# A change to a kernel

A Trainium2 kernel in Tile. Each change is traced through the code before it is run; then its result is given, and at the end why.

## The inputs

From the reference program:

~~~python
D_MODEL = 2048
BATCH = 1
SEQ = 256
DEPTH = 1
MEM_LEN = 256
ATT_HEADS = 8
HEAD_DIM = 128
ATT_WIDTH = ATT_HEADS * HEAD_DIM
IDX_HEADS = 16
IDX_DIM = 64
TOPK_MAX = 256
Q_BLOCK = 128
POOL_WINDOWS = (2, 4, 8, 16)
N_POOL = len(POOL_WINDOWS)
POOL_GROUP = 128
POOL_WIDTH = N_POOL * POOL_GROUP
MEM_HEADS = 4
MEM_WIDTH = MEM_HEADS * HEAD_DIM
N_BRANCH = 3
D_FF = 5632
ALPHA = (2 * DEPTH) ** 0.25
BETA = (8 * DEPTH) ** -0.25
LN_EPS = 1e-5
SPLIT_SIZES = (ATT_WIDTH, ATT_WIDTH, ATT_WIDTH, IDX_HEADS * IDX_DIM, IDX_DIM, IDX_HEADS, POOL_WIDTH, MEM_WIDTH, N_BRANCH * D_MODEL)
SPLIT_IDX = tuple(int(v) for v in np.cumsum(SPLIT_SIZES)[:-1])
D_IN = int(sum(SPLIT_SIZES))
kernel_name = "hybrid_dsa_pool_mem_macaron_deepnorm"
f32 = jnp.float32
_drawn_inputs = setup_inputs
def setup_inputs(seed: int = 0) -> dict:
    key = jax.random.key(seed)
    ks = jax.random.split(key, 21)
    L, D = DEPTH, D_MODEL
    def n(k, shape, scale):
        return jax.random.normal(k, shape, jnp.float32) * scale
    return {
        "x": n(ks[0], (BATCH, SEQ, D), 1.0),
        "mem": n(ks[1], (BATCH, MEM_LEN, D), 1.0),
        "w_ffn1_up": n(ks[2], (L, D, 2 * D_FF), D ** -0.5),
        "w_ffn1_down": n(ks[3], (L, D_FF, D), BETA * D_FF ** -0.5),
        "ln1_g": 1.0 + n(ks[4], (L, D), 0.02),
        "ln1_b": n(ks[5], (L, D), 0.02),
        "w_in": n(ks[6], (L, D, D_IN), D ** -0.5),
        "b_gate": n(ks[7], (L, N_BRANCH * D), 0.1),
        "w_mem_kv": n(ks[8], (L, D, 2 * MEM_WIDTH), D ** -0.5),
        "w_pool": n(ks[9], (L, N_POOL, POOL_GROUP, POOL_GROUP), POOL_GROUP ** -0.5),
        "pool_scale": 1.0 + n(ks[10], (L, POOL_WIDTH), 0.02),
        "w_br_att": n(ks[11], (L, ATT_WIDTH, D), ATT_WIDTH ** -0.5),
        "w_br_pool": n(ks[12], (L, POOL_WIDTH, D), POOL_WIDTH ** -0.5),
        "w_br_mem": n(ks[13], (L, MEM_WIDTH, D), MEM_WIDTH ** -0.5),
        "w_out": n(ks[14], (L, D, D), BETA * D ** -0.5),
        "ln2_g": 1.0 + n(ks[15], (L, D), 0.02),
        "ln2_b": n(ks[16], (L, D), 0.02),
        "w_ffn2_up": n(ks[17], (L, D, 2 * D_FF), D ** -0.5),
        "w_ffn2_down": n(ks[18], (L, D_FF, D), BETA * D_FF ** -0.5),
        "ln3_g": 1.0 + n(ks[19], (L, D), 0.02),
        "ln3_b": n(ks[20], (L, D), 0.02),
    }
def setup_inputs(seed=0):
    import zlib
    import numpy as np
    out = dict(_drawn_inputs(seed))
    spreads = {}
    factors = {'b_gate': 5.65,
     'pool_scale': 166.624,
     'ln2_g': 2.717,
     'ln2_b': 2.872,
     'ln3_g': 24.785,
     'ln3_b': 24.433,
     'mem': 4.005,
     'ln1_b': 3.775,
     'w_mem_kv': 3.942,
     'w_br_mem': 3.864,
     'w_br_att': 6.968}
    for name, (base, spread) in spreads.items():
        noise = np.random.default_rng([zlib.crc32(name.encode()), seed]).standard_normal(out[name].shape)
        drawn = base * np.exp(spread * noise) if base else spread * noise
        out[name] = __import__('jax').numpy.asarray(drawn.astype(out[name].dtype))
    for name, factor in factors.items():
        out[name] = (out[name] * factor).astype(out[name].dtype)
    return out
~~~

## The kernel

This version passes the check below.

~~~python
from contextlib import ExitStack
import numpy as np
import concourse.bass as bass
import concourse.tile as tile
from concourse import mybir
from concourse._compat import with_exitstack
F32 = mybir.dt.float32
F32R = mybir.dt.float32r
AF = mybir.ActivationFunctionType
ALU = mybir.AluOpType
AX = mybir.AxisListType
PSUM = bass.MemoryType.PSUM
DRAM = bass.MemoryType.DRAM
P = 128
SEQ = 256
D_MODEL = 2048
D_FF = 5632
KD = D_MODEL // P
KF = D_FF // P
NFF = D_FF // 512
ND = D_MODEL // 512
ATT_HEADS = 8
IDX_HEADS = 16
MEM_HEADS = 4
TOPK = 64
WINDOWS = (2, 4, 8, 16)
ALPHA = 2.0 ** 0.25
EPS = 1e-5
SCALE = P ** -0.5
BIG = 1e38
TAKEN = -3e38
W_CHUNKS = dict(q=(0, 1), k=(2, 3), v=(4, 5), qi=(6, 7), u=(8,), qm=(9,))
GL0 = 10
class Layer:
    def __init__(self, ctx, tc):
        self.tc, self.nc = tc, tc.nc
        pool = lambda name, **kw: ctx.enter_context(tc.tile_pool(name=name, bufs=1, **kw))
        self.sb = pool("sb")
        self.ps = pool("ps", space=PSUM)
        self.dram = pool("dram", space=DRAM)
        self.n = 0
    def tile(self, tag, shape, dt=F32, bufs=1):
        self.n += 1
        return self.sb.tile(shape, dt, name=f"{tag}_{self.n}", tag=tag, bufs=bufs)
    def page(self, dt=F32, tag="pg"):
        return self.tile(tag, [P, 1024], dt, 27 if tag == "pg" else 6)
    def pages(self, n, dt=F32R, tags=()):
        return [self.page(dt, tags[i] if i < len(tags) else "pg") for i in range(n)]
    def tmp(self, shape=(P, 512), dt=F32):
        return self.tile("tmp", list(shape), dt, 4)
    def acc(self):
        self.n += 1
        return self.ps.tile([P, 512], F32, name=f"acc_{self.n}", tag="acc", bufs=4)
    def tr(self):
        self.n += 1
        return self.ps.tile([P, 512], F32, name=f"tr_{self.n}", tag="tr", bufs=4)
    def split(self, h, l, src):
        self.nc.scalar.copy(h, src)
        self.nc.vector.tensor_sub(l, src, h.bitcast(F32))
    def split_scaled(self, h, l, src, scale):
        self.nc.scalar.activation(h, src, AF.Copy, scale=scale)
        self.nc.vector.scalar_tensor_tensor(l, src, scale, h.bitcast(F32), op0=ALU.mult, op1=ALU.subtract)
    def raw(self, shape=(P, 4, 512)):
        return self.tile("raw", list(shape), F32, 3)
    def load_w(self, src):
        raw = self.raw()
        self.nc.sync.dma_start(raw, src)
        out = []
        for i in range(2):
            h = self.tile("wh", [P, 2, 512], F32R, 4)
            l = self.tile("wl", [P, 2, 512], F32R, 4)
            self.split(h, l, raw[:, 2 * i:2 * i + 2, :])
            out.append((h, l))
        return out
    def gemm(self, act, w, groups, tail=0):
        nc = self.nc
        accs = [self.acc(), self.acc()]
        kts = 4 * groups
        def step(tt, kt, wh, wl):
            ah, al = act(kt, tt)
            for i, (a, b) in enumerate(((ah, wh), (ah, wl), (al, wh))):
                nc.tensor.matmul(accs[tt], lhsT=a, rhs=b, start=kt == 0 and i == 0, stop=kt == kts - 1 and i == 2)
        held = []
        for g in range(groups):
            ws = self.load_w(w[g])
            parts = [(4 * g + kk, ws[kk // 2][0][:, kk % 2, :], ws[kk // 2][1][:, kk % 2, :]) for kk in range(4)]
            if g >= groups - tail:
                held += parts
                continue
            for part in parts:
                for tt in range(2):
                    step(tt, *part)
        for tt in range(2):
            for part in held:
                step(tt, *part)
        return accs
    def act_pages(self, hp, lp):
        def act(kt, tt):
            s = slice((kt % 4) * 256 + tt * P, (kt % 4) * 256 + tt * P + P)
            return hp[kt // 4][:, s], lp[kt // 4][:, s]
        return act
    def transpose4(self, src):
        t = self.tr()
        for i in range(4):
            self.nc.tensor.transpose(t[:, i * P:(i + 1) * P], src[:, i * P:(i + 1) * P], self.ident)
        return t
    @staticmethod
    def part(page, tt):
        return page.rearrange("p (k t) -> p k t", k=4)[:, :, tt * P:(tt + 1) * P]
    def to_feature(self, src, hpage, lpage, tt, scale=None):
        t = self.transpose4(src).rearrange("p (k t) -> p k t", k=4)
        h, l = self.part(hpage, tt), self.part(lpage, tt)
        if scale is None:
            self.split(h, l, t)
        else:
            self.split_scaled(h, l, t, scale)
    def load_split_T(self, src, hp, lp):
        for i in range(2):
            raw = self.raw((P, 2, 1024))
            self.nc.sync.dma_start(raw, src[:, 8 * i:8 * i + 8, :].rearrange("p (a k) t -> p a (k t)", a=2))
            for j in range(2):
                self.split(hp[2 * i + j], lp[2 * i + j], raw[:, j, :])
    def ffn(self, xh, xl, w_up, w_down, resid, g, b, finish, before_last=None):
        nc = self.nc
        act = self.act_pages(xh, xl)
        hh, hl = [], []
        for j in range(NFF):
            a = self.gemm(act, w_up[j], 4)
            u = self.gemm(act, w_up[NFF + j], 4)
            ph, pl = self.page(F32R), self.page(F32R)
            for tt in range(2):
                t = self.tmp()
                nc.scalar.activation(t, a[tt], AF.Tanh, scale=0.5)
                nc.vector.scalar_tensor_tensor(t, t, 1.0, a[tt], op0=ALU.add, op1=ALU.mult)
                nc.vector.scalar_tensor_tensor(t, t, 0.25, u[tt], op0=ALU.mult, op1=ALU.mult)
                self.to_feature(t, ph, pl, tt)
            hh.append(ph)
            hl.append(pl)
        self.project_norm(self.act_pages(hh, hl), w_down, KF // 4, resid, g, b, finish, before_last)
    def project_norm(self, act, w, groups, resid, g, b, finish, before_last=None):
        nc = self.nc
        z = [self.page(tag="gt") for _ in range(ND)]
        gb = [self.page(tag="gt" if i < 2 else "pg") for i in range(ND)]
        stats = [self.tile("stats", [P, ND, 6], F32, 2) for _ in range(2)]
        for n in range(ND):
            s = slice(512 * n, 512 * n + 512)
            for tt in range(2):
                nc.gpsimd.dma_start(z[n][:, 512 * tt:512 * tt + 512], resid[tt * P:(tt + 1) * P, s])
            for i, v in enumerate((g, b)):
                nc.gpsimd.dma_start(gb[n][:, 512 * i:512 * i + 512],
                                    bass.AP(tensor=v.tensor, offset=v.offset + 512 * n, ap=[[0, P], [1, 512]]))
        for n in range(ND):
            if n == ND - 1 and before_last is not None:
                before_last()
            accs = self.gemm(act, w[n], groups, tail=2 if n == ND - 1 else 0)
            for tt in range(2):
                zz = z[n][:, 512 * tt:512 * tt + 512]
                nc.vector.scalar_tensor_tensor(zz, zz, ALPHA, accs[tt], op0=ALU.mult, op1=ALU.add)
                nc.vector.bn_stats(stats[tt][:, n, :], zz)
        sink = finish()
        for tt in range(2):
            with self.tc.high_priority():
                mv = self.tile("mv", [P, 8], F32, 2)
                nc.vector.bn_aggr(mv[:, 0:2], stats[tt])
                nc.vector.tensor_scalar(mv[:, 2:3], mv[:, 1:2], EPS, None, op0=ALU.add)
                nc.gpsimd.tensor_tensor(mv[:, 3:4], mv[:, 2:3], self.mhalf, op=ALU.pow)
                nc.vector.scalar_tensor_tensor(mv[:, 4:5], mv[:, 3:4], mv[:, 3:4], mv[:, 2:3],
                                               op0=ALU.mult, op1=ALU.mult)
                nc.vector.tensor_scalar(mv[:, 5:6], mv[:, 4:5], -0.5, 1.5, op0=ALU.mult, op1=ALU.add)
                nc.vector.tensor_mul(mv[:, 6:7], mv[:, 3:4], mv[:, 5:6])
                for n in range(ND):
                    zz = z[n][:, 512 * tt:512 * tt + 512]
                    nc.vector.scalar_tensor_tensor(zz, zz, mv[:, 0:1], gb[n][:, :512],
                                                   op0=ALU.subtract, op1=ALU.mult)
                    nc.vector.scalar_tensor_tensor(zz, zz, mv[:, 6:7], gb[n][:, 512:],
                                                   op0=ALU.mult, op1=ALU.add)
                    sink(tt, n, zz)
    def norm_to_feature(self, dram):
        def finish():
            hp = self.pages(ND)
            lp = self.pages(ND)
            self.out_pages = (hp, lp)
            def sink(tt, n, zz):
                self.to_feature(zz, hp[n], lp[n], tt)
                self.nc.gpsimd.dma_start(dram[tt * P:(tt + 1) * P, 512 * n:512 * n + 512], zz)
            return sink
        return finish
    def softmax(self, s, src, m):
        nc = self.nc
        st = self.tile("sm", [P, 4], F32, 4)
        nc.vector.tensor_reduce(st[:, 0:1], src, axis=AX.X, op=ALU.max, negate=True)
        nc.scalar.activation(s, src, AF.Exp, bias=st[:, 0:1], accum_out=st[:, 1:2])
        nc.vector.reciprocal(st[:, 2:3], st[:, 1:2])
        nc.vector.tensor_scalar(s, s, st[:, 2:3], None, op0=ALU.mult)
    def mm3(self, out, ah, al, bh, bl, start=True, stop=True):
        for i, (a, b) in enumerate(((ah, bh), (ah, bl), (al, bh))):
            self.nc.tensor.matmul(out, lhsT=a, rhs=b, start=start and i == 0, stop=stop and i == 2)
    def attend_heads(self, heads, qh, ql, kh, kl, vh, vl, oh, ol, base, causal, bias=None):
        nc = self.nc
        for i0 in range(0, heads, 2):
            o = self.tr()
            for i in (i0, i0 + 1):
                pt = self.tr()
                for tt in range(2):
                    m = P if causal and tt == 0 else 2 * P
                    qs = slice(i * 256 + tt * P, i * 256 + tt * P + P)
                    ks = slice(i * 256, i * 256 + m)
                    sc = self.tr()
                    self.mm3(sc[:, :m], qh[:, qs], ql[:, qs], kh[:, ks], kl[:, ks])
                    s = self.tile("s1", [P, 256], F32, 4)
                    if bias is not None:
                        dist, msel = bias
                        nc.vector.scalar_tensor_tensor(s[:, :m], dist[:, tt, :m], 2.0 ** -(base + i + 1), sc[:, :m],
                                                       op0=ALU.mult, op1=ALU.add)
                        nc.vector.tensor_tensor(s[:, :m], s[:, :m], msel[:, tt, :m], op=ALU.min)
                        self.softmax(s[:, :m], s[:, :m], m)
                    else:
                        self.softmax(s[:, :m], sc[:, :m], m)
                    for st in range(m // P):
                        c = (st * 2 + tt) * P
                        nc.tensor.transpose(pt[:, c:c + P], s[:, st * P:(st + 1) * P], self.ident)
                ph = self.tile("pt", [P, 2, 256], F32R, 2)
                pl = self.tile("pt", [P, 2, 256], F32R, 2)
                if causal:
                    for st in range(2):
                        self.split(ph[:, st, st * P:], pl[:, st, st * P:], pt[:, st * 384:st * 256 + 256])
                else:
                    self.split(ph.rearrange("p a t -> p (a t)"), pl.rearrange("p a t -> p (a t)"), pt)
                oo = o[:, (i - i0) * 256:(i - i0) * 256 + 256]
                for st in range(2):
                    t0 = P if causal and st else 0
                    vs = slice(st * 512 + i * P, st * 512 + i * P + P)
                    self.mm3(oo[:, t0:], vh[:, vs], vl[:, vs], ph[:, st, t0:], pl[:, st, t0:],
                             start=st == 0, stop=st == 1)
            c = slice(i0 * 256, i0 * 256 + 512)
            self.split(oh[:, c], ol[:, c], o)
@with_exitstack
def layer_kernel(ctx: ExitStack, tc: tile.TileContext, x, xT, memT, up1, down1, w_in, w_ki, w_wi, b_gate, w_kv, w_pool,
                 pool_scale, br_att, br_pool, br_mem, w_out, up2, down2, ln, consts, band_c, out):
    nc = tc.nc
    L = Layer(ctx, tc)
    L.ident = L.tile("ident", [P, P])
    nc.gpsimd.dma_start(L.ident, consts[:, 2048:2176])
    L.mhalf = L.tile("mhalf", [P, 1])
    nc.gpsimd.memset(L.mhalf, -0.5)
    pscale = L.tile("pscale", [P, 4])
    nc.gpsimd.dma_start(pscale, pool_scale)
    h1_d = L.dram.tile([SEQ, D_MODEL], F32, name="h1_d")
    h2_d = L.dram.tile([SEQ, D_MODEL], F32, name="h2_d")
    xh = L.pages(ND, tags=("gt",) * 3)
    xl = L.pages(ND, tags=("gt",) * 3)
    L.load_split_T(xT, xh, xl)
    mem = {}
    def load_mem():
        mem["h"], mem["l"] = L.pages(ND), L.pages(ND)
        L.load_split_T(memT, mem["h"], mem["l"])
    L.ffn(xh, xl, up1, down1, x, ln[0], ln[1], L.norm_to_feature(h1_d), load_mem)
    hh, hl = L.out_pages
    act = L.act_pages(hh, hl)
    def feature_chunk(accs, scale=None):
        ph, pl = L.page(F32R), L.page(F32R)
        for tt in range(2):
            t = L.tmp()
            if scale is None:
                nc.scalar.copy(t, accs[tt])
            else:
                nc.scalar.activation(t, accs[tt], AF.Copy, scale=scale)
            L.to_feature(t, ph, pl, tt)
        return ph, pl
    def token_chunk(accs):
        ph, pl = L.page(F32R), L.page(F32R)
        for tt in range(2):
            c = slice(512 * tt, 512 * tt + 512)
            L.split(ph[:, c], pl[:, c], accs[tt])
        return ph, pl
    mact = L.act_pages(mem["h"], mem["l"])
    km = feature_chunk(L.gemm(mact, w_kv[0], 4))
    vm = token_chunk(L.gemm(mact, w_kv[1], 4))
    def proj(name, i=0):
        return L.gemm(act, w_in[W_CHUNKS[name][i]], 4)
    dc = L.page()
    nc.gpsimd.dma_start(dc, consts[:, :1024])
    dist = dc[:, :512].rearrange("p (a s) -> p a s", a=2)
    cm = dc[:, 512:].rearrange("p (a s) -> p a s", a=2)
    kwh, kwl = L.pages(2), L.pages(2)
    raw = L.raw((P, 2, 1024))
    nc.sync.dma_start(raw, w_ki)
    for i in range(2):
        L.split(kwh[i], kwl[i], raw[:, i, :])
    rawi = L.tile("s1", [P, 256], F32, 4)
    nc.gpsimd.dma_start(rawi, w_wi)
    wih, wil = L.tile("s1", [P, 256], F32R, 4), L.tile("s1", [P, 256], F32R, 4)
    L.split(wih, wil, rawi)
    ki = L.page(F32R)
    nc.vector.memset(ki.bitcast(F32), 0.0)
    kt_ps = L.tr()
    for kt in range(KD):
        c = slice((kt % 8) * P, (kt % 8) * P + P)
        t = slice((kt % 4) * 256, (kt % 4) * 256 + 256)
        L.mm3(kt_ps[:, :256], kwh[kt // 8][:, c], kwl[kt // 8][:, c], hh[kt // 4][:, t], hl[kt // 4][:, t],
              start=kt == 0, stop=kt == KD - 1)
    for i in range(2):
        r, c = slice(64 * i, 64 * i + 64), slice(256 * i, 256 * i + 256)
        L.split(ki[r, c], ki[r, 512 + 256 * i:768 + 256 * i], kt_ps[r, :256])
    kih, kil = (ki[:, 512 * i:512 * i + 512].rearrange("p (a s) -> p a s", a=2) for i in range(2))
    wts = L.tile("wts", [P, 2, IDX_HEADS])
    for tt in range(2):
        wp = L.tr()
        for kt in range(KD):
            ah, al = act(kt, tt)
            c = slice(kt * IDX_HEADS, (kt + 1) * IDX_HEADS)
            L.mm3(wp[:, :IDX_HEADS], ah, al, wih[:, c], wil[:, c], start=kt == 0, stop=kt == KD - 1)
        nc.vector.tensor_scalar(wts[:, tt, :], wp[:, :IDX_HEADS], IDX_HEADS ** -0.5, None, op0=ALU.mult)
    sel = L.page()
    score = sel[:, :512].rearrange("p (a s) -> p a s", a=2)
    msel = sel[:, 512:].rearrange("p (a s) -> p a s", a=2)
    for ch in range(2):
        qih, qil = feature_chunk(proj("qi", ch))
        for i in range(4):
            for tt in range(2):
                m = P * (tt + 1)
                lg = L.tr()
                qs = slice(i * 256 + tt * P, i * 256 + tt * P + P)
                lgv = lg[:, :2 * m].rearrange("p (a s) -> p a s", a=2)
                L.mm3(lgv, qih[:, qs], qil[:, qs], kih[:, :, :m], kil[:, :, :m])
                rl = L.tmp()
                nc.scalar.activation(rl[:, :2 * m], lg[:, :2 * m], AF.Relu, scale=64 ** -0.5)
                for a in range(2):
                    hd = ch * 8 + i * 2 + a
                    if hd == 0:
                        nc.vector.tensor_scalar(score[:, tt, :m], rl[:, :m], wts[:, tt, 0:1], None, op0=ALU.mult)
                    else:
                        nc.vector.scalar_tensor_tensor(score[:, tt, :m], rl[:, a * m:a * m + m], wts[:, tt, hd:hd + 1],
                                                       score[:, tt, :m], op0=ALU.mult, op1=ALU.add)
    for tt in range(2):
        m = P * (tt + 1)
        work = score[:, tt, :m]
        nc.vector.tensor_tensor(work, work, cm[:, tt, :m], op=ALU.min)
        for r in range(TOPK // 8):
            m8 = L.tile("m8", [P, 8], F32, 2)
            nc.vector.max(m8, work)
            nc.vector.match_replace(work, m8, work, TAKEN)
        nc.vector.tensor_scalar(work, work, -2e38, 2 * BIG, op0=ALU.is_le, op1=ALU.mult)
        nc.vector.scalar_tensor_tensor(msel[:, tt, :m], work, -BIG, cm[:, tt, :m], op0=ALU.add, op1=ALU.min)
    qm = feature_chunk(proj("qm"), SCALE)
    mh, ml = L.page(F32R), L.page(F32R)
    L.attend_heads(MEM_HEADS, *qm, *km, *vm, mh, ml, 0, False)
    u = token_chunk(proj("u"))
    rc = L.page()
    nc.gpsimd.dma_start(rc, consts[:, 1024:2048])
    band = [L.page(F32R), L.page(F32R)]
    raw = L.raw((P, 2, 1024))
    nc.gpsimd.dma_start(raw, band_c)
    for i in range(2):
        nc.vector.tensor_copy(band[i], raw[:, i, :])
    raw = L.tmp()
    nc.gpsimd.dma_start(raw, w_pool)
    wph, wpl = L.tmp(dt=F32R), L.tmp(dt=F32R)
    L.split(wph, wpl, raw)
    ph, pl = L.page(F32R), L.page(F32R)
    for g in range(4):
        ps = L.tr()
        for st in range(2):
            for i in range(2):
                nc.tensor.matmul(ps[:, st * P:256], lhsT=u[i][:, st * 512 + g * P:st * 512 + g * P + P],
                                 rhs=band[st][:, g * 256 + st * P:g * 256 + 256],
                                 start=st == 0 and i == 0, stop=st == 1 and i == 1)
        pooled = L.tile("s1", [P, 256], F32, 4)
        nc.vector.tensor_mul(pooled, ps[:, :256], rc[:, g * 256:g * 256 + 256])
        qh, ql = L.tile("s1", [P, 256], F32R, 4), L.tile("s1", [P, 256], F32R, 4)
        L.split(qh, ql, pooled)
        mx = L.tr()
        L.mm3(mx[:, :256], wph[:, g * P:g * P + P], wpl[:, g * P:g * P + P], qh, ql)
        c = slice(g * 256, g * 256 + 256)
        L.split_scaled(ph[:, c], pl[:, c], mx[:, :256], pscale[:, g:g + 1])
    gates = {}
    def gate(c):
        for br in range(3):
            n = br * ND + c
            accs = L.gemm(act, w_in[GL0 + n], 4)
            bg = L.tmp()
            nc.gpsimd.dma_start(bg, bass.AP(tensor=b_gate.tensor, offset=b_gate.offset + 512 * n, ap=[[0, P], [1, 512]]))
            gt = gates[br, c] = L.page(tag="gt")
            for tt in range(2):
                s = gt[:, 512 * tt:512 * tt + 512]
                nc.vector.tensor_add(s, accs[tt], bg)
                nc.scalar.activation(s, s, AF.Tanh, scale=0.5)
    ah, al = L.pages(2), L.pages(2)
    def attend(hf):
        q = feature_chunk(proj("q", hf), SCALE)
        k = feature_chunk(proj("k", hf))
        v = token_chunk(proj("v", hf))
        L.attend_heads(4, *q, *k, *v, ah[hf], al[hf], 4 * hf, True, (dist, msel))
    attend(0)
    gate(0)
    attend(1)
    gate(1)
    yh, yl = [], []
    def branch(c):
        acts = ((L.act_pages(ah, al), br_att, 2), (L.act_pages([ph], [pl]), br_pool, 1),
                (L.act_pages([mh], [ml]), br_mem, 1))
        for br, (a, w, groups) in enumerate(acts):
            accs = L.gemm(a, w[c], groups)
            gt = gates[br, c]
            for tt in range(2):
                s = gt[:, 512 * tt:512 * tt + 512]
                nc.vector.scalar_tensor_tensor(s, s, 1.0, accs[tt], op0=ALU.add, op1=ALU.mult)
        yh.append(L.page(F32R))
        yl.append(L.page(F32R))
        for tt in range(2):
            g = [gates[br, c][:, 512 * tt:512 * tt + 512] for br in range(3)]
            nc.vector.tensor_add(g[0], g[0], g[1])
            nc.vector.tensor_add(g[0], g[0], g[2])
            L.to_feature(g[0], yh[c], yl[c], tt, 0.5)
    branch(0)
    gate(2)
    branch(1)
    gate(3)
    branch(2)
    branch(3)
    L.project_norm(L.act_pages(yh, yl), w_out, 4, h1_d, ln[2], ln[3], L.norm_to_feature(h2_d))
    def finish():
        def sink(tt, n, zz):
            nc.sync.dma_start(out[tt * P:(tt + 1) * P, 512 * n:512 * n + 512], zz)
        return sink
    L.ffn(*L.out_pages, up2, down2, h2_d, ln[4], ln[5], finish)
def _w(a):
    k, n = a.shape
    return np.ascontiguousarray(a.reshape(k // 512, 4, P, n // 512, 512).transpose(3, 0, 2, 1, 4))
def _t(a):
    return np.ascontiguousarray(a.T.reshape(-1, P, a.shape[0]).transpose(1, 0, 2))
def _constants():
    f = np.float32
    pos = np.arange(SEQ)
    dist = pos[None, :] - pos[:, None]
    tiles = lambda a: a.reshape(2, P, SEQ).transpose(1, 0, 2).reshape(P, 2 * SEQ)
    cnt = np.minimum(pos[None, :] + 1, np.array(WINDOWS)[:, None])
    rc = np.broadcast_to((f(1.0) / cnt.astype(f)).reshape(1, -1), (P, 4 * SEQ))
    consts = np.concatenate([tiles(dist).astype(f), tiles(np.where(dist <= 0, BIG, -BIG)).astype(f), rc,
                             np.eye(P, dtype=f)], axis=1)
    band = np.stack([((dist <= 0) & (dist > -w)).T * 1.0 for w in WINDOWS])
    band -= np.eye(SEQ)[None] * cnt[:, None, :]
    band = band.reshape(4, 2, P, SEQ).transpose(2, 1, 0, 3).reshape(P, 2, 4 * SEQ)
    return np.ascontiguousarray(consts, dtype=f), np.ascontiguousarray(band, dtype=f)
def kernel(x, mem, w_ffn1_up, w_ffn1_down, ln1_g, ln1_b, w_in, b_gate, w_mem_kv, w_pool, pool_scale, w_br_att,
           w_br_pool, w_br_mem, w_out, ln2_g, ln2_b, w_ffn2_up, w_ffn2_down, ln3_g, ln3_b):
    import concourse.bacc as bacc
    from concourse.bass_utils import run_bass_kernel_spmd
    consts, band = _constants()
    wi = np.asarray(w_in)[0]
    ki = wi[:, 4096:4160]
    rows = lambda a: np.ascontiguousarray(a.reshape(KD, P, -1).transpose(1, 0, 2))
    arrays = dict(
        x=np.ascontiguousarray(np.asarray(x)[0]),
        xT=_t(np.asarray(x)[0]),
        memT=_t(np.asarray(mem)[0]),
        up1=_w(np.asarray(w_ffn1_up)[0]),
        down1=_w(np.asarray(w_ffn1_down)[0]),
        w_in=_w(np.concatenate([wi[:, :4096], wi[:, 4176:]], axis=1)),
        w_ki=rows(np.concatenate([ki, ki], axis=1)).reshape(P, 2, 1024),
        w_wi=rows(wi[:, 4160:4176]).reshape(P, 256),
        b_gate=np.ascontiguousarray(np.asarray(b_gate)[0]),
        w_kv=_w(np.asarray(w_mem_kv)[0]),
        w_pool=np.ascontiguousarray(np.asarray(w_pool)[0].transpose(1, 0, 2)).reshape(P, 512),
        pool_scale=np.ascontiguousarray(np.asarray(pool_scale)[0].reshape(4, P).T),
        br_att=_w(np.asarray(w_br_att)[0]),
        br_pool=_w(np.asarray(w_br_pool)[0]),
        br_mem=_w(np.asarray(w_br_mem)[0]),
        w_out=_w(np.asarray(w_out)[0]),
        up2=_w(np.asarray(w_ffn2_up)[0]),
        down2=_w(np.asarray(w_ffn2_down)[0]),
    )
    for n, a in zip(("g1", "b1", "g2", "b2", "g3", "b3"), (ln1_g, ln1_b, ln2_g, ln2_b, ln3_g, ln3_b)):
        arrays[n] = np.ascontiguousarray(np.asarray(a)[0])
    arrays["consts"], arrays["band"] = consts, band
    nc = bacc.Bacc("TRN2", target_bir_lowering=False, num_devices=1)
    aps = {n: nc.dram_tensor(f"in_{n}", a.shape, mybir.dt.from_np(a.dtype), kind="ExternalInput").ap()
           for n, a in arrays.items()}
    out = nc.dram_tensor("out_0", (SEQ, D_MODEL), F32, kind="ExternalOutput").ap()
    with tile.TileContext(nc) as tc:
        layer_kernel(tc, aps["x"], aps["xT"], aps["memT"], aps["up1"], aps["down1"], aps["w_in"], aps["w_ki"],
                     aps["w_wi"], aps["b_gate"], aps["w_kv"], aps["w_pool"], aps["pool_scale"], aps["br_att"],
                     aps["br_pool"], aps["br_mem"], aps["w_out"], aps["up2"], aps["down2"],
                     [aps[n] for n in ("g1", "b1", "g2", "b2", "g3", "b3")], aps["consts"], aps["band"], out)
    r = run_bass_kernel_spmd(nc, [{f"in_{n}": a for n, a in arrays.items()}], core_ids=[0])
    return r.results[0]["out_0"].reshape(1, SEQ, D_MODEL)
~~~

## The check

Each version is built for the chip and then run in the instruction-level simulator with its race detector on. The run must end, and the outputs must be finite and agree with the reference within bounds. A version can fail by a data race, a semaphore race, a deadlock, NaN or inf, wrong values, a read of memory that it has not written, or a refusal by the build. The simulator fills memory that was never written with NaN and refuses most reads of bytes that still belong to an earlier tile. Tile gives a tile its slot at its first write; tiles of one tag take their slots in the order in which the code first writes them, while other ready work may be reordered; a deadlock over slots is found when the kernel is built. The race detector takes semaphore waits and drains, with what follows from them, as order. Queue order serves between TensorE's matmuls and transposes, except in the row-tile case below; on another engine it does not order a compute instruction's write after an earlier compute instruction's read, whatever the distance. It also counts as data races, when nothing orders them, two engines on one PSUM bank and 32-partition quadrant, reads included; two matmuls from different row tiles of one tiling mode into one bank and quadrant; and two Pool instructions in which different Q7 cores both read or both write the same 16 partitions, the cores being counted from each operand's start partition. A wait on an engine's compute instruction covers its earlier compute instructions. Most reads of SBUF or PSUM bytes last written under another tensor's name are refused, padding included.

## Change 1, to the kernel above

~~~diff
--- before.py
+++ after.py
@@ -62,17 +62,24 @@
         self.nc.vector.scalar_tensor_tensor(l, src, scale, h.bitcast(F32), op0=ALU.mult, op1=ALU.subtract)
     def raw(self, shape=(P, 4, 512)):
         return self.tile("raw", list(shape), F32, 3)
-    def load_w(self, src):
+    def load_w(self, src, paged=False, cut=False):
         raw = self.raw()
-        self.nc.sync.dma_start(raw, src)
+        if cut:
+            for i in range(2):
+                self.nc.sync.dma_start(raw[:, 2 * i:2 * i + 2, :], src[:, 2 * i:2 * i + 2, :])
+        else:
+            self.nc.sync.dma_start(raw, src)
         out = []
         for i in range(2):
-            h = self.tile("wh", [P, 2, 512], F32R, 4)
-            l = self.tile("wl", [P, 2, 512], F32R, 4)
+            if paged:
+                h, l = (self.page(F32R).rearrange("p (k n) -> p k n", k=2) for _ in range(2))
+            else:
+                h = self.tile("wh", [P, 2, 512], F32R, 4)
+                l = self.tile("wl", [P, 2, 512], F32R, 4)
             self.split(h, l, raw[:, 2 * i:2 * i + 2, :])
             out.append((h, l))
         return out
-    def gemm(self, act, w, groups, tail=0):
+    def gemm(self, act, w, groups, head=0, tail=0, before=None, cut=False):
         nc = self.nc
         accs = [self.acc(), self.acc()]
         kts = 4 * groups
@@ -82,17 +89,20 @@
                 nc.tensor.matmul(accs[tt], lhsT=a, rhs=b, start=kt == 0 and i == 0, stop=kt == kts - 1 and i == 2)
         held = []
         for g in range(groups):
-            ws = self.load_w(w[g])
+            if before is not None:
+                before(g)
+            ws = self.load_w(w[g], paged=g >= groups - tail and g < groups - 2, cut=cut and g == 0)
             parts = [(4 * g + kk, ws[kk // 2][0][:, kk % 2, :], ws[kk // 2][1][:, kk % 2, :]) for kk in range(4)]
-            if g >= groups - tail:
-                held += parts
+            held += parts
+            if g < head - 1 or groups > g + 1 > groups - tail:
                 continue
-            for part in parts:
-                for tt in range(2):
-                    step(tt, *part)
-        for tt in range(2):
-            for part in held:
+            if g == head - 1 or g >= groups - tail:
+                order = [(tt, part) for tt in range(2) for part in held]
+            else:
+                order = [(tt, part) for part in held for tt in range(2)]
+            for tt, part in order:
                 step(tt, *part)
+            held = []
         return accs
     def act_pages(self, hp, lp):
         def act(kt, tt):
@@ -114,18 +124,19 @@
             self.split(h, l, t)
         else:
             self.split_scaled(h, l, t, scale)
-    def load_split_T(self, src, hp, lp):
-        for i in range(2):
-            raw = self.raw((P, 2, 1024))
-            self.nc.sync.dma_start(raw, src[:, 8 * i:8 * i + 8, :].rearrange("p (a k) t -> p a (k t)", a=2))
-            for j in range(2):
-                self.split(hp[2 * i + j], lp[2 * i + j], raw[:, j, :])
-    def ffn(self, xh, xl, w_up, w_down, resid, g, b, finish, before_last=None):
+    def load_split_T(self, src, hp, lp, i, cuts=1):
+        raw = self.raw((P, 1024))
+        n = 1024 // cuts
+        for j in range(cuts):
+            c = slice(j * n, j * n + n)
+            self.nc.scalar.dma_start(raw[:, c], src[:, 4 * i:4 * i + 4, :].rearrange("p k t -> p (k t)")[:, c])
+            self.split(hp[i][:, c], lp[i][:, c], raw[:, c])
+    def ffn(self, xh, xl, w_up, w_down, resid, g, b, finish, before_last=None, before=None):
         nc = self.nc
         act = self.act_pages(xh, xl)
         hh, hl = [], []
         for j in range(NFF):
-            a = self.gemm(act, w_up[j], 4)
+            a = self.gemm(act, w_up[j], 4, head=2 if j == 0 and before is None else 0, before=before if j == 0 else None, cut=j == 0)
             u = self.gemm(act, w_up[NFF + j], 4)
             ph, pl = self.page(F32R), self.page(F32R)
             for tt in range(2):
@@ -136,8 +147,9 @@
                 self.to_feature(t, ph, pl, tt)
             hh.append(ph)
             hl.append(pl)
-        self.project_norm(self.act_pages(hh, hl), w_down, KF // 4, resid, g, b, finish, before_last)
-    def project_norm(self, act, w, groups, resid, g, b, finish, before_last=None):
+        self.project_norm(self.act_pages(hh, hl), w_down, KF // 4, resid, g, b, finish, before_last,
+                          tail=4 if before_last is None else 2)
+    def project_norm(self, act, w, groups, resid, g, b, finish, before_last=None, tail=4):
         nc = self.nc
         z = [self.page(tag="gt") for _ in range(ND)]
         gb = [self.page(tag="gt" if i < 2 else "pg") for i in range(ND)]
@@ -150,9 +162,8 @@
                 nc.gpsimd.dma_start(gb[n][:, 512 * i:512 * i + 512],
                                     bass.AP(tensor=v.tensor, offset=v.offset + 512 * n, ap=[[0, P], [1, 512]]))
         for n in range(ND):
-            if n == ND - 1 and before_last is not None:
-                before_last()
-            accs = self.gemm(act, w[n], groups, tail=2 if n == ND - 1 else 0)
+            last = n == ND - 1
+            accs = self.gemm(act, w[n], groups, tail=tail if last else 0, before=before_last if last else None)
             for tt in range(2):
                 zz = z[n][:, 512 * tt:512 * tt + 512]
                 nc.vector.scalar_tensor_tensor(zz, zz, ALPHA, accs[tt], op0=ALU.mult, op1=ALU.add)
@@ -235,7 +246,7 @@
             c = slice(i0 * 256, i0 * 256 + 512)
             self.split(oh[:, c], ol[:, c], o)
 @with_exitstack
-def layer_kernel(ctx: ExitStack, tc: tile.TileContext, x, xT, memT, up1, down1, w_in, w_ki, w_wi, b_gate, w_kv, w_pool,
+def layer_kernel(ctx: ExitStack, tc: tile.TileContext, x, xT, memT, up1, down1, w_in, w_kw, b_gate, w_kv, w_pool,
                  pool_scale, br_att, br_pool, br_mem, w_out, up2, down2, ln, consts, band_c, out):
     nc = tc.nc
     L = Layer(ctx, tc)
@@ -249,12 +260,15 @@
     h2_d = L.dram.tile([SEQ, D_MODEL], F32, name="h2_d")
     xh = L.pages(ND, tags=("gt",) * 3)
     xl = L.pages(ND, tags=("gt",) * 3)
-    L.load_split_T(xT, xh, xl)
-    mem = {}
-    def load_mem():
-        mem["h"], mem["l"] = L.pages(ND), L.pages(ND)
-        L.load_split_T(memT, mem["h"], mem["l"])
-    L.ffn(xh, xl, up1, down1, x, ln[0], ln[1], L.norm_to_feature(h1_d), load_mem)
+    mem = ([], [])
+    def load_mem(g):
+        if g in (4, 6, 8, 10):
+            for p in mem:
+                p.append(L.page(F32R))
+            L.load_split_T(memT, *mem, len(mem[0]) - 1)
+    def load_x(g):
+        L.load_split_T(xT, xh, xl, g, 2 if g == 0 else 1)
+    L.ffn(xh, xl, up1, down1, x, ln[0], ln[1], L.norm_to_feature(h1_d), load_mem, load_x)
     hh, hl = L.out_pages
     act = L.act_pages(hh, hl)
     def feature_chunk(accs, scale=None):
@@ -273,7 +287,7 @@
             c = slice(512 * tt, 512 * tt + 512)
             L.split(ph[:, c], pl[:, c], accs[tt])
         return ph, pl
-    mact = L.act_pages(mem["h"], mem["l"])
+    mact = L.act_pages(*mem)
     km = feature_chunk(L.gemm(mact, w_kv[0], 4))
     vm = token_chunk(L.gemm(mact, w_kv[1], 4))
     def proj(name, i=0):
@@ -284,33 +298,38 @@
     cm = dc[:, 512:].rearrange("p (a s) -> p a s", a=2)
     kwh, kwl = L.pages(2), L.pages(2)
     raw = L.raw((P, 2, 1024))
-    nc.sync.dma_start(raw, w_ki)
+    nc.sync.dma_start(raw, w_kw)
     for i in range(2):
         L.split(kwh[i], kwl[i], raw[:, i, :])
-    rawi = L.tile("s1", [P, 256], F32, 4)
-    nc.gpsimd.dma_start(rawi, w_wi)
-    wih, wil = L.tile("s1", [P, 256], F32R, 4), L.tile("s1", [P, 256], F32R, 4)
-    L.split(wih, wil, rawi)
     ki = L.page(F32R)
     nc.vector.memset(ki.bitcast(F32), 0.0)
-    kt_ps = L.tr()
+    kw_ps = L.tr()
     for kt in range(KD):
         c = slice((kt % 8) * P, (kt % 8) * P + P)
         t = slice((kt % 4) * 256, (kt % 4) * 256 + 256)
-        L.mm3(kt_ps[:, :256], kwh[kt // 8][:, c], kwl[kt // 8][:, c], hh[kt // 4][:, t], hl[kt // 4][:, t],
+        L.mm3(kw_ps[:, :256], kwh[kt // 8][:, c], kwl[kt // 8][:, c], hh[kt // 4][:, t], hl[kt // 4][:, t],
               start=kt == 0, stop=kt == KD - 1)
+    kw = L.tile("s1", [P, 256], F32, 4)
+    nc.scalar.copy(kw, kw_ps[:, :256])
+    kwsh, kwsl = L.tile("s1", [P, 256], F32R, 4), L.tile("s1", [P, 256], F32R, 4)
+    L.split(kwsh[:64, :], kwsl[:64, :], kw_ps[:64, :256])
+    both = L.tile("both", [64, P], F32R)
+    for i in range(2):
+        nc.vector.tensor_copy(both[:, 64 * i:64 * i + 64], L.ident[:64, :64])
+    kb_ps = L.tr()
+    for i, v in enumerate((kwsh, kwsl)):
+        nc.tensor.matmul(kb_ps[:, 256 * i:256 * i + 256], lhsT=both, rhs=v[:64, :], start=True, stop=True)
     for i in range(2):
         r, c = slice(64 * i, 64 * i + 64), slice(256 * i, 256 * i + 256)
-        L.split(ki[r, c], ki[r, 512 + 256 * i:768 + 256 * i], kt_ps[r, :256])
+        nc.scalar.copy(ki[r, c], kb_ps[r, :256])
+        nc.vector.tensor_copy(ki[r, 512 + 256 * i:768 + 256 * i], kb_ps[r, 256:])
     kih, kil = (ki[:, 512 * i:512 * i + 512].rearrange("p (a s) -> p a s", a=2) for i in range(2))
     wts = L.tile("wts", [P, 2, IDX_HEADS])
+    wt_ps = L.tr()
     for tt in range(2):
-        wp = L.tr()
-        for kt in range(KD):
-            ah, al = act(kt, tt)
-            c = slice(kt * IDX_HEADS, (kt + 1) * IDX_HEADS)
-            L.mm3(wp[:, :IDX_HEADS], ah, al, wih[:, c], wil[:, c], start=kt == 0, stop=kt == KD - 1)
-        nc.vector.tensor_scalar(wts[:, tt, :], wp[:, :IDX_HEADS], IDX_HEADS ** -0.5, None, op0=ALU.mult)
+        nc.tensor.transpose(wt_ps[:, tt * P:tt * P + P], kw[:, tt * P:tt * P + P], L.ident)
+        nc.vector.tensor_scalar(wts[:, tt, :], wt_ps[:, tt * P + 64:tt * P + 64 + IDX_HEADS], IDX_HEADS ** -0.5, None,
+                                op0=ALU.mult)
     sel = L.page()
     score = sel[:, :512].rearrange("p (a s) -> p a s", a=2)
     msel = sel[:, 512:].rearrange("p (a s) -> p a s", a=2)
@@ -448,7 +467,6 @@
     from concourse.bass_utils import run_bass_kernel_spmd
     consts, band = _constants()
     wi = np.asarray(w_in)[0]
-    ki = wi[:, 4096:4160]
     rows = lambda a: np.ascontiguousarray(a.reshape(KD, P, -1).transpose(1, 0, 2))
     arrays = dict(
         x=np.ascontiguousarray(np.asarray(x)[0]),
@@ -457,8 +475,7 @@
         up1=_w(np.asarray(w_ffn1_up)[0]),
         down1=_w(np.asarray(w_ffn1_down)[0]),
         w_in=_w(np.concatenate([wi[:, :4096], wi[:, 4176:]], axis=1)),
-        w_ki=rows(np.concatenate([ki, ki], axis=1)).reshape(P, 2, 1024),
-        w_wi=rows(wi[:, 4160:4176]).reshape(P, 256),
+        w_kw=rows(np.concatenate([wi[:, 4096:4160]] + [wi[:, 4160:4176]] * 4, axis=1)).reshape(P, 2, 1024),
         b_gate=np.ascontiguousarray(np.asarray(b_gate)[0]),
         w_kv=_w(np.asarray(w_mem_kv)[0]),
         w_pool=np.ascontiguousarray(np.asarray(w_pool)[0].transpose(1, 0, 2)).reshape(P, 512),
@@ -478,8 +495,7 @@
            for n, a in arrays.items()}
     out = nc.dram_tensor("out_0", (SEQ, D_MODEL), F32, kind="ExternalOutput").ap()
     with tile.TileContext(nc) as tc:
-        layer_kernel(tc, aps["x"], aps["xT"], aps["memT"], aps["up1"], aps["down1"], aps["w_in"], aps["w_ki"],
-                     aps["w_wi"], aps["b_gate"], aps["w_kv"], aps["w_pool"], aps["pool_scale"], aps["br_att"],
+        layer_kernel(tc, aps["x"], aps["xT"], aps["memT"], aps["up1"], aps["down1"], aps["w_in"], aps["w_kw"], aps["b_gate"], aps["w_kv"], aps["w_pool"], aps["pool_scale"], aps["br_att"],
                      aps["br_pool"], aps["br_mem"], aps["w_out"], aps["up2"], aps["down2"],
                      [aps[n] for n in ("g1", "b1", "g2", "b2", "g3", "b3")], aps["consts"], aps["band"], out)
     r = run_bass_kernel_spmd(nc, [{f"in_{n}": a for n, a in arrays.items()}], core_ids=[0])
~~~

### Trace

**1. The diff, hunk by hunk.**
- `load_w`: `paged` puts a group's h/l in "pg" tiles; `cut` splits its "raw" DMA in two.
- `gemm`: `head`, `before`, `cut`; `held` becomes a general queue.
- `load_split_T`: one page per call, raw [P,1024], DMA on the scalar queue.
- `ffn`: `before`, `head=2` for the second layer, `cut` on j=0, tail 2 or 4.
- `project_norm`: tail default 4; `before_last` runs per group.
- `layer_kernel`: `load_mem(g)` and `load_x(g)`; `mem` becomes a pair of lists.
- Index block: one `w_kw` replaces `w_ki` and `w_wi`; new kw, kwsh, kwsl (s1), `both` [64,128], kw_ps, kb_ps, wt_ps (tr).
- Host: `w_kw` array and argument list.

**2. `gemm` control flow by hand.**
- head=0, tail=0, groups=4: at g=0, `4 > 1 > 4` is false, so it steps at once with tt inside; `held = []` follows. This is the old order.
- head=2: g=0 has `0 < 1`, continue. g=1 equals head-1, so kt 0..7 run for tt=0, then for tt=1. g=2 and 3 run normally.
- tail=2, groups=11: g=8 gives 9 > 9, false, so it runs; g=9 gives 11 > 10 > 9, held; g=10 runs kt 36..43 per tt.
- tail=4, groups=11: g=7, 8, 9 held, g=10 runs. With groups=4, g=0..2 are held and g=3 runs all 16.

For each tt, kt=0 comes first with `start`, and kts-1 last with `stop`. Every kt is stepped once.

**3. Weight slots.** Does a held run outgrow wh/wl (4 each)? A group uses two of each. Head 2 holds two groups: 4. Tail 2 holds g=9, 10: 4. With tail 4, `g >= groups - tail and g < groups - 2` pages g=7, 8 (or 0, 1), leaving two groups in wh/wl. The slots they need belonged to groups 5 and 6, already stepped, or to the previous gemm. It fits exactly.

**4. Page slots, "pg" = 27.**
- ffn1 down: 22 hidden pages + 2 gb = 24. `load_mem` at g=4 adds 2 (26), at g=6 would make 28. By then groups 0..5 of the last column are issued, and group g is the final reader of hh[g], hl[g], so up to 12 pages come free. The later pairs likewise rely on earlier code only. hp/lp then need 8 beside mem 8, gb 2 and held activations 4: 22.
- w_out: yh/yl 8, gb 2, weights 8: 18; hp/lp make 26.
- ffn2 down: 24 + 8 weight pages exceeds 27, but g=7 follows seven consumed groups, 14 pages. No page waits on work behind itself.
- ffn2 up: eight input pages plus hidden pages pass 27 at j=9. Does that jam? The j=9 products sit in tmp and tr after both accs are read, so the four accs free and the j=10 gemms need no page; after them the eight inputs are released. The diff changes only the j=0 order here.

**5. raw and the scalar DMAs.** "raw" has 3 slots, sized to [P,4,512]; [P,1024] fits. Each raw is freed by splits that need only their targets. In `load_x(g)` the pages come from tiles made beforehand, and group g writes page g before `act(kt)` reads `hp[kt // 4]`. For g=0, two 512-column halves cover 1024. `src[:, 4i:4i+4, :]` is contiguous [P,4,256], flattening to the layout `act_pages` uses. The `u` gemm comes after all four. For memT, calls at g=4, 6, 8, 10 give indices 0..3, so `mact` has four filled pages. The DMA queues do not order DMAs among themselves, as the Trainium skill says under two DMAs through one engine; the two `cut` DMAs write disjoint halves and the splits depend on what they read.

**6. `w_kw` layout.** 64 + 4·16 = 128 columns; `rows` gives (P,16,128), reshaped to (P,2,1024). Slice `(kt % 8) * P` picks one kt. kw_ps rows 0..63 are the key, 64..79 the first weight copy, with the same three products and full start/stop.

**7. Key duplication.** kwsh/kwsl are written and read only on `[:64]`, so no unwritten rows enter. `both` columns 0..63 and 64..127 are each the identity, both written before use. out[m, t] = v[m mod 64, t] over K=64, M=128, N=256, which is legal. Both matmuls start at partition 0, hence the same row tile. They share a bank with two starts: does the second destroy the first? The PSUM page says `first_mm` clears bits, not data, and the first is complete, so columns 0..255 stay readable. h and l are already F32R values and multiply 1.0, so copying them into ki returns the old split. Row r goes to row r; the off-diagonal zeros come from the memset.

**8. PSUM sharing.** kw_ps is read by scalar and vector, kb_ps by both, and wt_ps is read by vector between two transposes. Does that collide? Each is a single tile, and Tile serializes two engines on one bank within a tensor. Three tr tiles fit in four slots.

**9. Weights.** kw has all 128 rows copied as F32. The transpose puts feature 64+j at column 64+j; `tt * P + 64` for 16 columns reads exactly those. The fp32 transpose with `ident` is the form `transpose4` uses; the second cannot spoil the first, which is consumed by `wts` beforehand. s1 holds three of four slots.

**10. SBUF bytes per partition.** pg 110592, gt 24576, tmp 8192, raw 24576, wh 16384, wl 16384, s1 4096, pt 4096 sum to 208896. ident 512, both 512, stats 192, wts 128, and mhalf, pscale, mv, sm, m8 together 212 bring 210452. The usable 224 − 16 KiB is about 208 KiB. About 2,400 bytes remain, enough for small padding.

**11. Names.** `kt_ps`, `wih`, `rawi` and host `ki` have no readers left; the `layer_kernel` call matches its new signature. `mem` is unpacked in order as hp, lp.

**12. Weighing.** No fault was found. The riskiest access is the paged weights in the ffn2 tail, closed by `g >= groups - tail` coming after seven consumed groups; next is kb_ps with two starts, closed by each being a complete single matmul. The forecast is a pass, with residual doubt about builder rules for the K=64 F32R matmul.

Verdict before the run: it passes the check (chance of passing: 88 in 100).

### Result

The version passed the check.

## Why change 1 passed

A near version deadlocked:

~~~text
DeadlockException: Deadlock detected!
Tile pg_752_4570 (needed by I-4580, InstTensorTensor from kernel.py::59) is waiting for a slot of tag 'pg' of pool 'sb' (bufs=27); all of that tag's slots are held by pg_110_675, pg_111_676, pg_160_975, pg_161_976, pg_210_1275, pg_211_1276, pg_260_1575, pg_261_1576, pg_310_1875, pg_311_1876, pg_360_2175, pg_361_2176, pg_410_2475, pg_411_2476, pg_460_2775, pg_461_2776, pg_510_3075, pg_511_3076, pg_560_3375, pg_561_3376, pg_572_3405, pg_573_3406, pg_60_375, pg_61_376, pg_747_4565, pg_748_4566, pg_751_4569.
[cut]
~~~

From that version to this one (the hunks that bear on the fault; 4 others are left out):

~~~diff
--- before.py
+++ after.py
@@ -163,7 +163,6 @@
                                     bass.AP(tensor=v.tensor, offset=v.offset + 512 * n, ap=[[0, P], [1, 512]]))
         for n in range(ND):
-            if n == ND - 1 and before_last is not None:
-                before_last()
-            accs = self.gemm(act, w[n], groups, tail=tail if n == ND - 1 else 0)
+            last = n == ND - 1
+            accs = self.gemm(act, w[n], groups, tail=tail if last else 0, before=before_last if last else None)
             for tt in range(2):
                 zz = z[n][:, 512 * tt:512 * tt + 512]
@@ -262,9 +261,10 @@
     xh = L.pages(ND, tags=("gt",) * 3)
     xl = L.pages(ND, tags=("gt",) * 3)
-    mem = {}
-    def load_mem():
-        mem["h"], mem["l"] = L.pages(ND), L.pages(ND)
-        for i in range(ND):
-            L.load_split_T(memT, mem["h"], mem["l"], i)
+    mem = ([], [])
+    def load_mem(g):
+        if g in (4, 6, 8, 10):
+            for p in mem:
+                p.append(L.page(F32R))
+            L.load_split_T(memT, *mem, len(mem[0]) - 1)
     def load_x(g):
         L.load_split_T(xT, xh, xl, g, 2 if g == 0 else 1)
~~~

The place where the near version jams is memory loading at the first FFN's last down column. There `pg` holds 22 hidden pages and 2 `gb` pages, so only 3 of 27 slots are free.

The near version called `before_last()` ahead of the whole column's `gemm`. Its message names 27 holders: those 24, plus pg_747, pg_748 and pg_751. By allocation order these are likely h0, h1 and l0; pg_752, l1, waits in the `tensor_sub` of `split`. Page 1's raw therefore stays held, and the raws of pages 2 and 3 take the other two of three `raw` slots. The column's weight raws come later in that tag, so its matmuls cannot run and release hidden pages.

The message prints the full `pg`; the `raw` half follows from the code and the rule that one tag's tiles are first written in code order.

Now `if g in (4, 6, 8, 10):` asks for one pair at a time. At g=4 the total is at most 26. At g=6 it would be 28, but the weight raws of groups 0 to 5 already precede that request, and those groups are the last readers of their hidden pages.

The original kernel also requested eight pages early. It used two raws of two pages each, leaving the third slot for weights.

On a chip. No chip run of this version is shown, and a pass in the simulator leaves that open.

The trace in hindsight. The forecast was right. Step 4 decided it: 24, 26, then 28, with groups 0 to 5 ahead of the second request. The gap is in step 5, "Each raw is freed by splits that need only their targets": those targets need `pg` slots, and a raw stuck on one can block the later weight raws, which is the near version's deadlock. Step 12 named the paged weights and kb_ps as riskiest and passed over `load_mem`. The recounts agree: 210452 bytes, about 2,400 left, and the ffn2 page total passes 27 at j=9 (8 + 20 = 28). The pass settles the doubt about builder rules for the K=64 F32R matmul.

To carry over. When a change moves or splits a preload, count the waiting page slots together with the staging slots: if its stalled raws fill that tag ahead of the weight raws whose matmuls free the pages, the build deadlocks.
